# A change to a kernel

A Trainium2 kernel in raw Bass. Each change is traced through the code before it is run; then its result is given, and at the end why.

## The inputs

From the reference program:

~~~python
D_MODEL = 1024
BATCH = 1
SEQ = 512
DEPTH = 1
DEC_BATCH = 1
DEC_SEQ = 32
PAST_LEN = 1024
CHUNK = 64
N_META = 16
CONV_CH = 512
CONV_WIDTH = 31
SB_HEADS = 8
SB_HEAD_DIM = 64
SB_WIDTH = SB_HEADS * SB_HEAD_DIM
MIX_WIDTH = CONV_CH + SB_WIDTH
IN_WIDTH = 2 * CONV_CH + 3 * SB_WIDTH
Q_BLOCK = 128
N_GROUPS = 4
EXPERTS_PER_GROUP = 8
N_EXPERTS = N_GROUPS * EXPERTS_PER_GROUP
TOP_K = 2
D_EXPERT = 256
EPS = 1e-6
kernel_name = 'hymba_conformer_stickbreak_hmoe_stream'
_drawn_inputs = setup_inputs
def setup_inputs(seed: int = 0) -> dict:
    key = jax.random.key(seed)
    ks = jax.random.split(key, 24)
    f32 = jnp.float32
    nrm = lambda k, shape, s: jax.random.normal(k, shape, f32) * s
    return {
        'x_prompt': nrm(ks[0], (BATCH, SEQ, D_MODEL), 1.0),
        'x_sample': nrm(ks[1], (DEC_BATCH, DEC_SEQ, D_MODEL), 1.0),
        'cache_k': nrm(ks[2], (DEPTH, DEC_BATCH, PAST_LEN, SB_HEADS, SB_HEAD_DIM), 1.0),
        'cache_v': nrm(ks[3], (DEPTH, DEC_BATCH, PAST_LEN, SB_HEADS, SB_HEAD_DIM), 1.0),
        'cache_conv': nrm(ks[4], (DEPTH, DEC_BATCH, CONV_WIDTH - 1, CONV_CH), 0.5),
        'meta_tokens': nrm(ks[5], (N_META, D_MODEL), 1.0),
        'g_mix': 1.0 + nrm(ks[6], (DEPTH, D_MODEL), 0.02),
        'w_in': nrm(ks[7], (DEPTH, D_MODEL, IN_WIDTH), D_MODEL ** -0.5),
        'conv_w': nrm(ks[8], (DEPTH, CONV_WIDTH, CONV_CH), CONV_WIDTH ** -0.5),
        'conv_b': nrm(ks[9], (DEPTH, CONV_CH), 0.02),
        'conv_ln_g': 1.0 + nrm(ks[10], (DEPTH, CONV_CH), 0.02),
        'conv_ln_b': nrm(ks[11], (DEPTH, CONV_CH), 0.02),
        'g_sb': 1.0 + nrm(ks[12], (DEPTH, SB_WIDTH), 0.02),
        'w_out': nrm(ks[13], (DEPTH, MIX_WIDTH, D_MODEL), MIX_WIDTH ** -0.5),
        'g_ffn': 1.0 + nrm(ks[14], (DEPTH, D_MODEL), 0.02),
        'w_router_group': nrm(ks[15], (DEPTH, D_MODEL, N_GROUPS), D_MODEL ** -0.5),
        'b_router_group': nrm(ks[16], (DEPTH, N_GROUPS), 0.01),
        'w_router_expert': nrm(ks[17], (DEPTH, D_MODEL, N_EXPERTS), D_MODEL ** -0.5),
        'b_router_expert': nrm(ks[18], (DEPTH, N_EXPERTS), 0.01),
        'w_expert_in': nrm(ks[19], (DEPTH, N_EXPERTS, D_MODEL, 2 * D_EXPERT), D_MODEL ** -0.5),
        'w_expert_out': nrm(ks[20], (DEPTH, N_EXPERTS, D_EXPERT, D_MODEL), D_EXPERT ** -0.5),
        'g_final': 1.0 + nrm(ks[21], (D_MODEL,), 0.02),
    }
def setup_inputs(seed=0):
    import zlib
    import numpy as np
    out = dict(_drawn_inputs(seed))
    spreads = {}
    factors = {'conv_ln_b': 3.663,
     'g_ffn': 2.726,
     'b_router_group': 8.0,
     'b_router_expert': 4.091,
     'g_final': 2.749}
    for name, (base, spread) in spreads.items():
        noise = np.random.default_rng([zlib.crc32(name.encode()), seed]).standard_normal(out[name].shape)
        drawn = base * np.exp(spread * noise) if base else spread * noise
        out[name] = __import__('jax').numpy.asarray(drawn.astype(out[name].dtype))
    for name, factor in factors.items():
        out[name] = (out[name] * factor).astype(out[name].dtype)
    return out
~~~

## The kernel

This version passes the check below. Parts that the changes do not touch are left out, as marked.

~~~python
from contextlib import ExitStack
import concourse.bass as bass
from concourse import mybir
ALU = mybir.AluOpType
ACT = mybir.ActivationFunctionType
AX = mybir.AxisListType
F32 = mybir.dt.float32
F32R = mybir.dt.float32r
BF16 = mybir.dt.bfloat16
I32 = mybir.dt.int32
U32 = mybir.dt.uint32
P = 128
D = 1024
KD = D // P
# ... lines 15 to 20 left out
COLS = S0 + TS
HALF = COLS // 2
ROWS = [P, P, P, P, COLS - 4 * P]
NC = len(ROWS)
# ... lines 25 to 30 left out
NG, EPG, NE, FE = 4, 8, 32, 256
# ... lines 32 to 34 left out
PAIRS = NE // 2
# ... lines 36 to 49 left out
def build(nc, x_prompt, x_sample, cache_k, cache_v, cache_conv, meta, g_mix, w_in, conv_w, conv_b,
          ln_g, ln_b, g_sb, w_out, g_ffn, w_rg, b_rg, w_re, b_re, w_ei, w_eo, g_fin,
          y_p, y_s, nk_p, nv_p, ncv_p, nk_s, nv_s, ncv_s):
    with ExitStack() as ctx:
# ... lines 54 to 57 left out
        ps = ctx.enter_context(nc.psum_tensor("ps", [P, 8, 512], F32))
        x = sb("x", [P, NC, D])
        def sb_rounded(name, cols):
            with nc.sbuf_tensor(name, [P, cols], F32R) as t:
# ... lines 62 to 65 left out
        cw = sb("cw", [P, 8192])
# ... lines 67 to 75 left out
        ident = sb("ident", [P, P])
# ... lines 77 to 81 left out
        tril = sb("tril", [P, P], BF16)
        onesb = sb("onesb", [P, P], BF16)
# ... lines 84 to 89 left out
        bias36 = sb("bias36", [P, NG + NE])
# ... lines 91 to 93 left out
        h2t = [lowf[:, 4608 + 1024 * b:5632 + 1024 * b].rearrange("p (k t) -> p k t", k=KD) for b in range(2)]
# ... lines 95 to 136 left out
        h2 = [vflat[:, 0:1024], uflat[:, 0:1024]]
        gff = vflat[:, 1024:2048]
        sq2 = uflat[:, 1024:2048]
        wrt = vflat[:, 2048:2048 + KD * (NG + NE)].rearrange("p (k n) -> p k n", k=KD)
# ... lines 141 to 172 left out
        lg = vflat[:, 2336:2336 + NC * 36].rearrange("p (c n) -> p c n", c=NC)
        few32 = vflat[:, 2516:2516 + NE]
# ... lines 175 to 179 left out
        io32 = early(192, NE)
# ... lines 181 to 191 left out
        ecol = cwt[:, :, :].rearrange("p i j -> p (i j)")[:, TILE:TILE + NE]
# ... lines 193 to 196 left out
        ex = late(1312, NC * NE)
        tmp = late(1472, NC * 2 * NE)
# ... lines 199 to 201 left out
        cnt = sb("cnt", [1, NE + 1], I32)
# ... lines 203 to 211 left out
        h2_dram = nc.dram_tensor("h2_dram", (COLS, D), F32, kind="Internal").ap()
        tab_dram = nc.dram_tensor("tab_dram", (COLS * NE, 4), F32, kind="Internal").ap()
# ... lines 214 to 226 left out
        wi_rest_loaded = {e: sem(f"wi_rest_loaded{e}") for e in range(NE - 2 * HALVED, NE)}
# ... lines 228 to 282 left out
        res_done = sem("res_done")
        x2_ready = sem("x2_ready")
        ssq2_ready = sem("ssq2_ready")
        h2_ready = sem("h2_ready")
        h2_turned = sem("h2_turned")
        h2t_ready = sem("h2t_ready")
        logit_done = sem("logit_done")
        h2_stored = [sem(f"h2_stored{b}") for b in range(2)]
        gsub_ready = sem("gsub_ready")
        gexp_ready = sem("gexp_ready")
        picks_ready = sem("picks_ready")
        pos_done = sem("pos_done")
        at_ready = sem("at_ready")
        places_ready = sem("places_ready")
        entries_ready = sem("entries_ready")
# ... lines 298 to 329 left out
        y_loaded = [sem(f"y_loaded{c}") for c in range(NC)]
        gfn_loaded = sem("gfn_loaded")
        sum_ready = sem("sum_ready")
        ssq3_ready = sem("ssq3_ready")
        yo_ready = sem("yo_ready")
# ... lines 335 to 340 stand in the diff
        for unit, (q0, p0, blocks) in enumerate([(S0, 32, 9), (512, 0, 5)]):
            for n in range(blocks):
                own = n == 0
                b = blocks - 1 - n
                st = dict(unit=unit, n=HEADS * 32, first=own, last=n == blocks - 1,
# ... lines 346 to 350 left out
        for lst, bufs in ((few, cs_few), (many, cs)):
            for j, st in enumerate(lst):
# ... lines 353 to 359 left out
        for s, st in enumerate(steps):
# ... lines 361 to 365 left out
        for q, st in enumerate(order):
# ... lines 367 to 396 left out
        def each_further_tile(eng, tile, before=lambda: None):
            eng.wait_ge(ent_ready, 1)
            most = eng.value_load(cnt[0:1, NE:NE + 1], min_val=0, max_val=COLS)
            with eng.If(most > TILE):
# ... lines 401 to 403 left out
                with eng.Fori(0, NE) as e:
# ... lines 405 to 411 left out
        def _(sp):
# ... lines 413 to 415 left out
            for r, g in enumerate((g_mix, conv_b, ln_g, ln_b, g_sb)):
# ... lines 417 to 439 left out
            for j, lo in enumerate(starts):
# ... lines 441 to 471 left out
            def load_router():
                sp.wait_ge(av_done, NS)
                sp.dma_start(wrt[:, :, 0:NG], w_rg[0].rearrange("(p k) n -> p k n", p=P)).then_inc(router_loaded, 16)
                sp.dma_start(wrt[:, :, NG:], w_re[0].rearrange("(p k) n -> p k n", p=P)).then_inc(router_loaded, 16)
                sp.dma_start(gff, g_ffn[0:1].broadcast_to([P, D])).then_inc(router_loaded, 16)
                sp.dma_start(bias36[:, 0:NG], b_rg[0:1].broadcast_to([P, NG])).then_inc(router_loaded, 16)
                sp.dma_start(bias36[:, NG:], b_re[0:1].broadcast_to([P, NE])).then_inc(router_loaded, 16)
# ... lines 479 to 500 left out
            load_wi(3)
            load_wo(1)
            load_one_wo(5)
            store_small()
            sp.wait_ge(mixa_ready, NI)
# ... lines 506 to 520 stand in the diff
            sp.wait_ge(h2_stored[0], 16 * 3)
            sp.wait_ge(h2_stored[1], 16 * 2)
            sp.wait_ge(gsub_ready, 3)
            sp.wait_ge(gathered[0], 16)
            load_wi(5)
            load_one_wo(4)
# ... lines 527 to 552 left out
            def more(n, e, t):
                sp.wait_ge(more_free, n + 1)
                sp.dma_start(more_tab, tab_dram[bass.ds(t * (TILE * NE), TILE * NE), :].rearrange(
                    "(s m) f -> s m f", m=NE)[:, bass.ds((e % 2) * PAIRS + e // 2, 1), :].rearrange(
# ... lines 557 to 563 left out
            for c in range(NC):
                for k, dst in enumerate((y0[c], y1[c])):
                    lo = k * COLS + P * c
                    sp.dma_start(dst[0:ROWS[c], :], y_dram[lo:lo + ROWS[c], :]).then_inc(y_loaded[c], 16)
            for c in range(NC):
# ... lines 569 to 571 left out
                elif c < 4:
# ... lines 573 to 578 left out
        def _(pool):
# ... lines 580 to 587 left out
            const(pool.memset(ident[:, :], 1.0))
# ... lines 589 to 592 left out
            const(pool.memset(tril[:, :], 1.0))
            const(pool.memset(onesb[:, :], 1.0))
# ... lines 595 to 600 left out
            keep(ident[:, :], ALU.is_equal, 1)
# ... lines 602 to 604 left out
            keep(tril[:, :], ALU.is_gt, -1)
# ... lines 606 to 630 left out
            for q in range(NQ):
# ... lines 632 to 668 left out
                elif st["first"]:
# ... lines 670 to 678 left out
            pool.wait_ge(res_done, 1)
# ... lines 680 to 682 left out
            iota(io32, [[1, NE]])
            iota(colid, [[P, NC]], by_partition=1)
            iota(fall4, [[-1, NG]], base=NG)
            iota(iotile, [[32, 2], [1, 8], [8, 4]])
            iota(ecol, [[1, PAIRS], [PAIRS, 2]])
            pool.memset(lg[:, 4, :], 0.0).then_inc(zero_ready, 1)
            pool.memset(top8[:, 4, :], 0.0).then_inc(zero_ready, 1)
            pool.memset(pick[4], 0.0).then_inc(zero_ready, 1)
# ... lines 691 to 698 stand in the diff
            pool.wait_ge(tab_ready, 1)
            pool.wait_ge(h2_stored[0], 16 * 3)
            pool.wait_ge(h2_stored[1], 16 * 2)
            pool.wait_ge(zero_ready, EARLY_CONST + 3)
            def gather(g):
                b = g % ROW_BUFS
# ... lines 705 to 708 left out
                pool.indirect_dma_start(
                    out=xg[b], out_offset=None, in_=h2_dram,
# ... lines 711 to 742 left out
            def more(n, e, t):
# ... lines 744 to 749 left out
                pool.indirect_dma_start(
                    out=xg[0][0:TILE], out_offset=None, in_=h2_dram,
# ... lines 752 to 761 left out
            def table():
                for b in range(ROW_BUFS):
                    pool.wait_ge(scattered[b], 16 * len(range(b, PAIRS - 1, ROW_BUFS)))
                pool.memset(fill, BIGF).then_inc(pool_chain, 1)
                pool.wait_ge(pool_chain, 8)
                pool.dma_start(tab_dram.rearrange("(p r) f -> p (r f)", p=P), fill).then_inc(tab_filled, 16)
                pool.wait_ge(tab_filled, 16)
                for k in range(2):
                    for c in range(NC):
                        w = ROWS[c]
                        pool.indirect_dma_start(
                            out=tab_dram, out_offset=bass.IndirectOffsetOnAxis(ap=adr[k][0:w, c:c + 1].bitcast(U32), axis=0),
                            in_=ent[k][0:w, c, :], in_offset=None, bounds_check=COLS * NE - 1,
                            oob_is_err=False).then_inc(tab_stored, 16)
                pool.wait_ge(tab_stored, 16 * 2 * NC)
                pool.sem_inc(more_free, 1)
            each_further_tile(pool, more, table)
# ... lines 779 to 782 left out
        def _(pe):
            pe.wait_ge(const_ready, N_CONST)
            pe.wait_ge(vec_loaded, 16 * 5)
            pe.transpose(ps[:, 7, 0:24], vecrow[0:24, :], ident[0:24, 0:24]).then_inc(small_turned, 1)
            def turn_input(c):
# ... lines 788 to 791 left out
                pt = ps[:, 2 * (c % 2):2 * (c % 2) + 2, :].rearrange("p b (k t) -> p (b k) t", t=P)
                for k in range(KD):
                    mm = pe.transpose(pt[:, k, 0:w], h1[c % 2][0:w, P * k:P * k + P], ident[0:w, 0:w])
                mm.then_inc(h_turned, 1)
            def values(c, between):
                w, cols = ROWS[c], slice(P * c, P * c + ROWS[c])
                if c >= 2:
                    pe.wait_ge(v_ready, c - 1 if c < 4 else c)
                if c == 0:
                    pe.wait_ge(ht_ready, 1)
                    for k in range(KD):
# ... lines 803 to 806 left out
                        mm = pe.matmul(ps[:, 4, :], ht[:, k, cols], wv[:, k, :], start=k == 0, stop=k == KD - 1,
                                       skip_group_check=True)
                elif c < NC - 1:
                    pe.wait_ge(ht_hi_ready, ROUNDED_AT[c])
                    for m, (h, wts) in enumerate(((ht_hi, wv_hi), (ht_hi, wv_lo), (ht_lo, wv_hi))):
# ... lines 812 to 815 left out
                        for k in range(KD):
                            if c == 1 and m < 2 and k % 2 == 0:
                                pe.wait_ge((w_hi_ready, w_lo_ready)[m], k // 2 + 1)
                            mm = pe.matmul(ps[:, 4 + c % 2, :], h[:, k, cols], wts[:, k, :],
                                           start=m == 0 and k == 0, stop=m == 2 and k == KD - 1, skip_group_check=True)
                else:
                    pe.wait_ge(ht_ready, c + 1)
                    for k in range(KD):
                        for n in range(2):
                            mm = pe.matmul(ps[w * n:w * n + w, 4 + n, 0:CC // 2], ht[:, k, cols],
                                           wv[:, k, CC // 2 * n:CC // 2 * n + CC // 2], start=k == 0, stop=k == KD - 1,
                                           skip_group_check=True)
                mm.then_inc(v_done, 1)
            def spare(n):
                for _ in range(n):
                    pe.matmul(ps[:, 6, 0:P], ident[:, :], ident[:, :], start=True, stop=True)
# ... lines 832 to 838 left out
            for i in range(NI):
                mm = pe.transpose(ps[:, 7, 31 * i:31 * i + 31], convrow[0:TAPS, P * i:P * i + P], ident[0:TAPS, 0:TAPS])
            mm.then_inc(small_turned, 1)
            pe.wait_ge(hist_loaded, 16)
            for i in range(NI):
                mm = pe.transpose(ps[:, 6, 30 * i:30 * i + 30], histrow[0:HIST, P * i:P * i + P], ident[0:HIST, 0:HIST])
            mm.then_inc(small_turned, 1)
            values(NC - 1, None)
            def product(j, half, k, w, h, first, last):
                cols = slice(HALF * half, HALF * half + HALF)
                return pe.matmul(ps[:, proj_bank(j) + half, 0:HALF], w[:, k, :], h[:, k, cols], start=first, stop=last,
                                 skip_group_check=True)
# ... lines 851 to 864 left out
            for j in range(1, 16):
# ... lines 866 to 869 left out
                elif j == 3:
                    pe.wait_ge(small_ready, 3)
                elif 4 <= j < 12 and j % 2 == 0:
                    pe.wait_ge(sig_done, (j - 4) // 2 + 1)
                elif 4 <= j < 12:
                    pe.wait_ge(u_done, (j - 5) // 2 + 1)
                elif j >= 12:
                    pe.wait_ge(qk_done, j - 11)
                for half in range(2):
                    for k in range(KD):
                        for m, (w, h) in enumerate(((w_hi[j % HSLOTS], ht_hi), (w_hi[j % HSLOTS], ht_lo), (w_lo[j % WSLOTS], ht_hi))):
                            mm = product(j, half, k, w, h, k == 0 and m == 0, k == KD - 1 and m == 2)
                mm.then_inc(proj_done, 1)
            def turn_ck(n):
# ... lines 884 to 886 left out
                for i in range(NI):
                    mm = pe.transpose(ps[:, CK_BANK[n], P * i:P * i + P], ckraw[:, b, P * i:P * i + P], ident[:, :])
# ... lines 889 to 902 left out
            def scores(st):
# ... lines 904 to 907 left out
                if "pair" in st:
# ... lines 909 to 912 left out
                    for a in range(2):
                        mm = pe.matmul(ps[:, bank + a, 0:P], identb[:, :], negb[:, :], start=False, stop=True,
                                       skip_group_check=True)
# ... lines 916 to 919 left out
                for i in range(NI):
                    if st["own"]:
                        keys = kt[:, i, q0:q0 + 32]
                    elif st["unit"] == 0:
# ... lines 924 to 929 left out
                    mm = pe.matmul(z[r0:r1, 64 * i:64 * i + 64], keys, qpair[:, 1 - st["unit"], i, :],
                                   start=i == 0, stop=True, skip_group_check=True)
                if st["own"]:
                    mm = pe.matmul(z[r0:r1, 0:st["n"]], identb[r0:r1, r0:r1],
                                   negb[r0:r1, r0:r1].unsqueeze(1).broadcast_to([r1 - r0, HEADS, 32]),
                                   start=False, stop=True, skip_group_check=True)
                mm.then_inc(z_ready, 1)
            def reduce_later(st):
# ... lines 938 to 941 left out
                if "pair" in st:
                    bank, c0 = st["bank"], P * st["b"]
                    if not st["first"]:
                        for a in range(2):
                            pe.matmul(ps[:, bank + a, P:n], nones[:, :], st["old"][:, a, c0 + P:512], start=False, stop=True,
                                      skip_group_check=True)
                    for a in range(2):
                        mm = pe.matmul(ps[:, bank + a, 0:n], ntri[:, :], el[s % 3][:, a, 0:n], start=False, stop=True,
                                       skip_group_check=True)
                else:
                    if not st["first"]:
                        pe.matmul(ps[:, st["bank"], 0:n], nones[:, :], st["old"][:, 0:n], start=False, stop=True,
                                  skip_group_check=True)
                    mm = pe.matmul(scored(st), ntri[r0:r1, r0:r1], of_step(el[s % 3], st), start=False, stop=True,
                                   skip_group_check=True)
                mm.then_inc(zr_ready, 1)
            def weigh(st):
                s, w, b = st["s"], wt[st["s"] % 3], st["b"]
                r0, r1 = st["rows"]
                if "pair" in st:
                    if st["first"] and st["pair"]:
                        pe.wait_ge(o_ready, st["pair"])
                    elif st["first"]:
                        pe.wait_ge(ckt_ready[0], 1)
                    pe.wait_ge(w_ready, s + 1)
                    for a in range(2):
                        lo = P * st["pair"] + 64 * a
                        mm = pe.matmul(ps[64 * a:64 * a + 64, 0, P * b:512], v[:, b, lo:lo + 64], w[:, a, 0:st["n"]],
                                       start=st["first"], stop=True, skip_group_check=True)
                else:
                    pe.wait_ge(w_ready, s + 1)
                    for h in (0, 2, 4, 6, 1, 3, 5, 7):
                        if st["own"]:
                            vals = v[r0:r1, 4, 64 * h:64 * h + 64]
                        elif st["unit"] == 0:
# ... lines 977 to 984 left out
                        mm = pe.matmul(ps[p:p + 32, 1, n:n + 64], w[r0:r1, 0, 32 * h:32 * h + 32], vals,
                                       start=st["first"] and st["unit"] == 0 and h % 2 == 0, stop=True, skip_group_check=True)
# ... lines 987 to 1001 left out
            def turn_few():
                pe.wait_ge(onorm_ready, 1)
                for unit in range(2):
                    mm = pe.transpose(ps[:, order[MEAN_AT]["bank"] + unit, 320:320 + P], ot[:, P * unit:P * unit + P], ident[:, :])
                mm.then_inc(o_turned, 1)
            def head_sums(i):
# ... lines 1008 to 1010 left out
                elif i < 3:
                    pe.wait_ge(mixb_ready, i + 1)
                pe.matmul(ps[:, SUM_BANK[i], 0:512], headsum, osq[i % 2], start=True, stop=True).then_inc(osq_summed, 1)
            def turn_ko(c):
# ... lines 1015 to 1019 left out
                for i in range(NI):
                    mm = pe.transpose(ps[0:w, KO_BANK[c], P * i:P * i + P], kt[:, i, P * c:P * c + w], ident[:, :])
                mm.then_inc(ko_turned, 1)
            def turn_co():
                pe.wait_ge(mixb_ready, NC)
                for b, lo in enumerate((US - HIST, US + TS)):
                    for i in range(NI):
# ... lines 1027 to 1033 stand in the diff
                    if c == 0 or c == 1:
                        pe.wait_ge(mixa_ready if k < NI else mixb_ready, k + 1 if k < NI else k - 2)
                if w < P:
                    for k in ks:
                        for n in ns:
                            mm = pe.matmul(ps[w * n:w * n + w, OUT_BANK[c] + n, :], mixt[:, k, P * c:P * c + w],
                                           wout[:, k, 512 * n:512 * n + 512], start=k == LATE[0], stop=k == LATE[-1],
                                           skip_group_check=True)
                    mm.then_inc(res_done, 1)
                    return
                for n in ns:
                    for k in ks:
                        if n == ns[0]:
                            ready(k)
                        mm = pe.matmul(ps[0:w, OUT_BANK[c] + n, :], mixt[:, k, P * c:P * c + w],
                                       wout[:, k, 512 * n:512 * n + 512], start=k == LATE[0], stop=k == LATE[-1],
                                       skip_group_check=True)
                if ks[-1] == LATE[-1] and ns[-1] == 1:
                    mm.then_inc(res_done, 1)
            pe.wait_ge(v_ready, NC + 1)
            pe.wait_ge(qpair_ready, 1 + 2 * NI)
            for q in range(NQ + 3):
# ... lines 1056 to 1072 left out
                if q in NORM_AT:
                    head_sums(NORM_AT.index(q))
                if q == NQ + 1:
# ... lines 1076 to 1078 left out
                    project(0, LATE[0:2])
            pe.wait_ge(w_ready, NS)
            project(2, LATE[0:2], (0,))
            head_sums(3)
            project(2, LATE[0:2], (1,))
            pe.wait_ge(lnv_ready, 1)
            project(1, LATE[0:2])
            project(0, (6,))
            project(1, (6,))
            project(0, (7,))
# ... lines 1089 to 1121 stand in the diff
                pe.wait_ge(x2_ready, NC + 1)
                for c in range(NC):
                    w = ROWS[c]
                    mm = pe.matmul(ps[:, 5, 0:NE], onesb[0:w, :], mb[0:w, NE * c:NE * c + NE],
                                   start=c == 0, stop=c == NC - 1, skip_group_check=True)
# ... lines 1127 to 1142 stand in the diff
                for c in range(NC):
                    w = ROWS[c]
                    for half in range(2):
                        for k in range(2):
                            mm = pe.matmul(ps[TILE * half:TILE * half + TILE, 7, 0:PAIRS], place[c][0:w, k, :],
                                           gentry[c][0:w, k].rearrange("p (g h) -> p h g", h=2)[:, half],
                                           start=k == 0 and c == 0, stop=k == 1 and c == NC - 1, skip_group_check=True)
                mm.then_inc(gates_summed, 1)
            def busy(n):
                for _ in range(n):
                    pe.matmul(ps[:, 7, 0:P], ident[:, :], ident[:, :], start=True, stop=True)
            turn_co()
            project(0, LATE[4:])
            project(1, LATE[4:])
            turn_h2(0)
            project(2, LATE[2:], (0,))
            pe.wait_ge(x2_ready, 1)
            logits(0)
            turn_h2(1)
# ... lines 1162 to 1188 stand in the diff
                pe.wait_ge(gathered[g % ROW_BUFS], g // ROW_BUFS * 16 + 16)
                if g >= 1:
                    pe.wait_ge(xt_ready, g)
                for k in range(KD):
                    mm = pe.transpose(ps[:, k // 4, P * (k % 4):P * (k % 4) + P], xg[g % ROW_BUFS][:, P * k:P * k + P], ident[:, :])
                mm.then_inc(xg_turned, 1)
            def gate_up(g):
# ... lines 1196 to 1202 left out
                for k in range(KD):
# ... lines 1204 to 1209 left out
                    for half in range(2):
                        mm = pe.matmul(ps[TILE * half:TILE * half + TILE, gu_bank(g), :],
                                       xt[:, k, TILE * half:TILE * half + TILE], wi_at(2 * g + half, k),
                                       start=k == 0, stop=k == KD - 1, skip_group_check=True)
                mm.then_inc(gu_done, 1)
            def turn_act(g):
# ... lines 1216 to 1218 left out
                for k in range(2):
                    mm = pe.transpose(ps[:, 6, P * k:P * k + P], gact[:, P * k:P * k + P], ident[:, :])
                mm.then_inc(act_turned, 1)
            def down(g):
# ... lines 1223 to 1229 left out
                for m in range(2):
                    for k in range(2):
                        for half in range(2):
                            mm = pe.matmul(ps[TILE * half:TILE * half + TILE, 4 + m, :],
                                           gact_t[:, k, TILE * half:TILE * half + TILE],
                                           wo[(2 * g + half) % WO_SLOTS][:, k, 512 * m:512 * m + 512], start=k == 0, stop=k == 1,
                                           skip_group_check=True)
# ... lines 1237 to 1244 left out
            def more(n, e, t):
                pe.wait_ge(more_gathered, n * 16 + 16)
                pe.sem_inc(pe_passed, 1)
                for k in range(KD):
                    mm = pe.transpose(ps[:, k // 4, P * (k % 4):P * (k % 4) + TILE], xg[0][0:TILE, P * k:P * k + P],
                                      ident[0:TILE, 0:TILE])
# ... lines 1251 to 1259 left out
                for k in range(2):
                    mm = pe.transpose(ps[:, 6, P * k:P * k + TILE], gact[0:TILE, P * k:P * k + P],
                                      ident[0:TILE, 0:TILE])
# ... lines 1263 to 1274 left out
            def sum_in(c, n, lhs, rhs, first):
# ... lines 1276 to 1278 left out
                return pe.matmul(ps[lo:lo + w, b, :], lhs, rhs[:, 512 * n:512 * n + 512], start=first, stop=not first,
                                 skip_group_check=True)
            def residual_in(c):
                w = ROWS[c]
                for n in range(2):
                    sum_in(c, n, ident[0:w, 0:w], x[0:w, c, :], True)
            def rows_in(c):
# ... lines 1286 to 1288 left out
                if c == 4:
                    pe.wait_ge(y_loaded[4], 32)
                    for n in range(2):
                        mm = sum_in(4, n, ident[0:w, 0:w], y1[4][0:w, :], False)
                mm.then_inc(res_done, 1)
# ... lines 1294 to 1301 left out
            pe.wait_ge(places_ready, NC + 1)
# ... lines 1303 to 1310 left out
        def _(act):
# ... lines 1312 to 1319 left out
            def copy_v(c):
                w = ROWS[c]
                act.wait_ge(v_done, c + 1)
                if w == P:
                    act.copy(v[0:w, c, :], ps[0:w, 4 + c % 2, :]).then_inc(v_ready, 1)
                    return
                for n in range(2):
                    act.copy(v[0:w, c, CC // 2 * n:CC // 2 * n + CC // 2], ps[w * n:w * n + w, 4 + n, 0:CC // 2]).then_inc(v_ready, 1)
            act.wait_ge(small_turned, 1)
            act.copy(vt[:, :], ps[:, 7, 0:24]).then_inc(small_ready, 1)
            def upper_wv(q):
                act.wait_ge(wv_loaded[q], 16)
                act.copy(wv_hi[:, 2 * q:2 * q + 2, :], wv[:, 2 * q:2 * q + 2, :]).then_inc(w_hi_ready, 1)
            def upper(j):
# ... lines 1334 to 1336 left out
                act.copy(w_hi[j % HSLOTS], win[j % WSLOTS]).then_inc(w_hi_ready, 1)
# ... lines 1338 to 1351 left out
            act.copy(cwt[:, :, :], ps[:, 7, 0:NI * TAPS].rearrange("p (i j) -> p i j", i=NI)).then_inc(small_ready, 1)
            act.wait_ge(small_turned, 3)
            act.copy(u[:, :, US:US + HIST], ps[:, 6, 0:NI * HIST].rearrange("p (i j) -> p i j", i=NI)).then_inc(small_ready, 1)
# ... lines 1355 to 1375 left out
            def copy_ck(n):
                b = 7 - n
                act.wait_ge(ck_turned, n + 1)
                act.copy(ckt[:, :, P * b:P * b + P], ps[:, CK_BANK[n], :].rearrange("p (i t) -> p i t", i=NI)).then_inc(ckt_ready[0], 1)
# ... lines 1380 to 1416 left out
            for q in range(NQ + 2):
# ... lines 1418 to 1423 left out
                if q - 1 in NORM_AT[0:2]:
                    head_roots(NORM_AT.index(q - 1))
            ln_roots()
            head_roots(2)
            head_roots(3)
            for i in range(NI):
                act.wait_ge(norm_ready, i + 1)
                act.activation(mixt[:, i, :], yc[:, i, :], ACT.Silu, bias=vt[:, 16 + i:17 + i],
# ... lines 1432 to 1452 stand in the diff
            sumsq_x2(1)
# ... lines 1454 to 1464 stand in the diff
            act.activation(ex, ex, ACT.Exp).then_inc(gexp_ready, 1)
            def silu(g):
                act.wait_ge(gu_done, g + 1)
                if g >= 1:
                    act.wait_ge(act_turned, g)
# ... lines 1470 to 1499 left out
        def _(dve):
# ... lines 1501 to 1504 left out
            def link(ins):
                chain[0] += 1
                ins.then_inc(dve_chain, 1)
                dve.wait_ge(dve_chain, chain[0])
# ... lines 1509 to 1520 left out
            def copy_ht(c):
                w = ROWS[c]
                dve.wait_ge(h_turned, c + 1)
                pt = ps[:, 2 * (c % 2):2 * (c % 2) + 2, :].rearrange("p b (k t) -> p (b k) t", t=P)
                dve.tensor_tensor(ht[:, :, P * c:P * c + w], pt[:, :, 0:w],
# ... lines 1526 to 1528 left out
            def high_part(c):
                cols = slice(P * c, P * c + ROWS[c])
                dve.wait_ge(ht_ready, c + 1)
                dve.tensor_copy(ht_hi[:, :, cols], ht[:, :, cols]).then_inc(ht_hi_ready, 1)
            def low_part(c):
                cols = slice(P * c, P * c + ROWS[c])
# ... lines 1535 to 1537 left out
                dve.tensor_tensor(ht_lo[:, :, cols], ht[:, :, cols], ht_hi[:, :, cols].bitcast(F32), ALU.subtract).then_inc(ht_lo_ready, 1)
# ... lines 1539 to 1695 left out
            for q in range(NQ + 2):
                if q - 3 in pair_end:
                    pair_out(pair_end.index(q - 3))
# ... lines 1699 to 1711 left out
                if q - 3 in pair_end:
                    head_squares(pair_end.index(q - 3))
# ... lines 1714 to 1736 left out
            normed(3)
            copy_co(0)
            copy_co(1)
            def wide(t, n):
                return t.unsqueeze(2).broadcast_to([P, NC, n])
            def c3(t):
# ... lines 1743 to 1786 stand in the diff
                link(dve.tensor_scalar(gother[0:w], gscore[0:w], gfirst[0:w], 1.0, ALU.is_equal, ALU.subtract))
                le3 = lge.rearrange("p (g e) -> p g e", g=NG)
                link(dve.scalar_tensor_tensor(le3, gother[0:w].unsqueeze(2).broadcast_to([w, NG, EPG]), -NEG, le3,
                                              ALU.mult, ALU.add))
                link(dve.max(top8[0:w, c, :], lge))
                link(dve.max_index(at8[0:w, :], top8[0:w, c, :], lge))
                link(dve.tensor_scalar(picked[0:w, :], at8[0:w, 0:2], beyond[0:w, c:c + 1], None, ALU.add))
                link(dve.tensor_tensor(pick[c][0:w], io32[0:w].unsqueeze(1).broadcast_to([w, 2, NE]),
                                       picked[0:w].unsqueeze(2).broadcast_to([w, 2, NE]), ALU.is_equal))
# ... lines 1796 to 1803 stand in the diff
                        ins = dve.tensor_reduce(at[0:w, c, k:k + 1], few32[0:w], AX.X, ALU.add)
                        if k == 0:
                            link(ins)
                else:
                    t = tmp[0:w, 0:2 * NE].rearrange("p (k e) -> p k e", k=2)
# ... lines 1809 to 1815 stand in the diff
                                  at[0:w, c, :].unsqueeze(2).broadcast_to([w, 2, TILE]), ALU.is_equal).then_inc(places_ready, 1)
            def entries(c):
                w = ROWS[c]
                dve.tensor_tensor(entry[c][0:w], pick[c][0:w].unsqueeze(2).broadcast_to([w, 2, 2, NE]),
                                  low2[0:w, c].unsqueeze(3).broadcast_to([w, 2, 2, NE]), ALU.mult).then_inc(entries_ready, 1)
            dve.wait_ge(router_loaded, 16 * 5)
            residual(0)
# ... lines 1823 to 1826 left out
            link(dve.tensor_scalar(low2[:, :, 1, 1], low2[:, :, 1, 1], float(COLS), None, ALU.add))
            normed_h2(0)
            residual(1)
            normed_h2(1)
            residual(2)
            normed_h2(2)
# ... lines 1833 to 1856 stand in the diff
            g12 = sm[:, 40:40 + 2 * NC].rearrange("p (c k) -> p c k", c=NC)
            dve.tensor_tensor(e2, m2, m1, ALU.subtract).then_inc(gsub_ready, 1)
            dve.tensor_tensor(c3(ex), lg[:, :, NG:NG + NE], m1.unsqueeze(2).broadcast_to([P, NC, NE]), ALU.subtract).then_inc(gsub_ready, 1)
            dve.wait_ge(tab_summed, 1)
            sums2 = ps[:, 6, 0:2 * PAIRS].rearrange("p (f g) -> p g f", f=2)
# ... lines 1862 to 1874 left out
            for c in range(NC):
                w = ROWS[c]
                dve.tensor_tensor(gentry[c][0:w], pick[c][0:w], g12[0:w, c, :].unsqueeze(2).broadcast_to([w, 2, NE]),
                                  ALU.mult).then_inc(gentry_ready, 1)
            def further_tiles():
# ... lines 1880 to 1885 left out
                for c in range(NC):
                    link(dve.tensor_tensor(t5[:, c], pick[c], ecol.unsqueeze(1).broadcast_to([P, 2, NE]), ALU.mult))
                ad = sm[:, 50:60].rearrange("p (c k) -> p c k", c=NC)
                link(dve.tensor_reduce(ad, t5, AX.X, ALU.add))
                link(dve.scalar_tensor_tensor(ad, at, float(NE), ad, ALU.mult, ALU.add))
                for k in range(2):
                    link(dve.tensor_tensor(adr[k], ad[:, :, k], beyond, ALU.add))
                dve.wait_ge(pos_done, NC + 1)
                link(dve.tensor_reduce(sm[0:1, 60:61], ps[0:1, 5, 0:NE], AX.X, ALU.max))
                link(dve.tensor_copy(cnt[:, 0:NE], ps[0:1, 5, 0:NE]))
                dve.tensor_copy(cnt[:, NE:NE + 1], sm[0:1, 60:61]).then_inc(ent_ready, 1)
# ... lines 1897 to 1931 left out
            dve.tensor_tensor(pick15, tokens, tab[:, PAIRS - 1, 0:1].broadcast_to([P, COLS]), ALU.is_equal).then_inc(places_ready, 1)
# ... lines 1933 to 1938 left out
            def add_experts(c):
                w = ROWS[c]
                dve.wait_ge(res_done, NC + c + 1)
# ... lines 1942 to 1945 left out
                for n in range(2):
                    cols = slice(512 * n, 512 * n + 512)
                    ins = dve.tensor_tensor(x[0:w, c, cols], y0[c][0:w, cols], ps[w * n:w * n + w, range(8)[sum_banks[c]][n], :], ALU.add)
# ... lines 1949 to 1985 left out
def kernel(**inputs):
# ... lines 1987 to 1996 left out
    for i, shape in enumerate(_OUTS):
# ... lines 1998 to 2000 left out
    return tuple(r.results[0][f"out_{i}"] for i in range(len(_OUTS)))
~~~

## The check

Each version is built for the chip and then run in the instruction-level simulator with its race detector on. The run must end, and the outputs must be finite and agree with the reference within bounds. A version can fail by a data race, a semaphore race, a deadlock, NaN or inf, wrong values, a read of memory that it has not written, or a refusal by the build. The simulator fills memory that was never written with NaN and refuses most reads of bytes that still belong to an earlier tile.

## Change 1, to the kernel above

~~~diff
--- before.py
+++ after.py
@@ -335,6 +335,9 @@
         yo_stored = sem("yo_stored")
         lnr_done = sem("lnr_done")
         lnv_ready = sem("lnv_ready")
+        ORDER = (0, 1, 2, 4, 3)
+        TURN = tuple(ORDER.index(c) for c in range(NC))
+        X2_AT = (1, 2, 3, 6, 5)
         N_CONST = 16
         EARLY_CONST = 9
         few, many = [], []
@@ -506,15 +509,15 @@
             sp.wait_ge(mixb_ready, NC)
             sp.wait_ge(small_stored, 16 * 8)
             load_wi(0)
-            for c in range(NC):
-                if c == 4:
+            for s, c in enumerate(ORDER):
+                if s == 4:
                     sp.wait_ge(res_done, NC)
                     load_wi(4)
-                sp.wait_ge(h2_ready, c + 1)
-                sp.dma_start(h2_dram[P * c:P * c + ROWS[c], :], h2[c % 2][0:ROWS[c], :]).then_inc(h2_stored[c % 2], 16)
-                if c == 1:
+                sp.wait_ge(h2_ready, s + 1)
+                sp.dma_start(h2_dram[P * c:P * c + ROWS[c], :], h2[s % 2][0:ROWS[c], :]).then_inc(h2_stored[s % 2], 16)
+                if s == 1:
                     load_wi(1)
-                elif c == 2:
+                elif s == 2:
                     load_wo(0)
             load_wi(6)
             sp.wait_ge(logit_done, NC)
@@ -691,8 +694,8 @@
             pool.memset(early(258, NC + 2 * NC), 0.0).then_inc(zero_ready, 1)
             pool.memset(ent[0], 0.0).then_inc(zero_ready, 1)
             pool.memset(ent[1], 0.0).then_inc(zero_ready, 1)
-            for c in range(NC):
-                if c == 4:
+            for c in ORDER:
+                if c == ORDER[-1]:
                     pool.wait_ge(res_done, NC)
                     pool.memset(cw[:, 0:1024 * ROW_BUFS], 0.0).then_inc(zero_ready, 1)
                 root(stat[0:ROWS[c], 32 + c:33 + c])
@@ -1027,7 +1030,7 @@
                         mm = pe.transpose(ps[0:HIST, b, P * i:P * i + P], u[:, i, lo:lo + HIST], ident[:, :])
                     mm.then_inc(co_turned, 1)
             LATE = (4, 5, 6, 7, 0, 1, 2, 3)
-            OUT_BANK = (4, 6, 2, 6, 2)
+            OUT_BANK = (4, 6, 2, 2, 6)
             def project(c, ks, ns=(0, 1)):
                 w = ROWS[c]
                 def ready(k):
@@ -1089,33 +1092,34 @@
             project(1, (7,))
             def turn_h2(c):
                 w = ROWS[c]
-                pe.wait_ge(h2_ready, c + 1)
-                if c >= 1:
-                    pe.wait_ge(h2t_ready, c)
+                s = TURN[c]
+                pe.wait_ge(h2_ready, s + 1)
+                if s >= 1:
+                    pe.wait_ge(h2t_ready, s)
                 else:
                     pe.wait_ge(co_ready, 2)
                 pt = ps[:, 0:2, :].rearrange("p b (k t) -> p (b k) t", t=P)
                 for k in range(KD):
-                    mm = pe.transpose(pt[:, k, 0:w], h2[c % 2][0:w, P * k:P * k + P], ident[0:w, 0:w])
+                    mm = pe.transpose(pt[:, k, 0:w], h2[s % 2][0:w, P * k:P * k + P], ident[0:w, 0:w])
                 mm.then_inc(h2_turned, 1)
             def logits(c):
                 if c == 0:
                     pe.wait_ge(router_loaded, 16 * 5)
                     pe.wait_ge(mixb_ready, NC)
-                if c >= 2:
-                    pe.wait_ge(at_ready, c - 1)
-                w = ROWS[c]
-                pe.wait_ge(h2t_ready, c + 1)
+                s, w = TURN[c], ROWS[c]
+                if s >= 2:
+                    pe.wait_ge(at_ready, s - 1)
+                pe.wait_ge(h2t_ready, s + 1)
                 for k in range(KD):
-                    mm = pe.matmul(ps[0:w, 4 + c % 2, 0:36], h2t[c % 2][:, k, 0:w], wrt[:, k, :],
+                    mm = pe.matmul(ps[0:w, 4 + s % 2, 0:36], h2t[s % 2][:, k, 0:w], wrt[:, k, :],
                                    start=k == 0, stop=k == KD - 1, skip_group_check=True)
                 mm.then_inc(logit_done, 1)
             def positions(c):
-                w = ROWS[c]
-                pe.wait_ge(picks_ready, c + 1)
-                for a in range(c + 1):
+                s, w = TURN[c], ROWS[c]
+                pe.wait_ge(picks_ready, s + 1)
+                for a in ORDER[0:s + 1]:
                     r = ROWS[a]
-                    mm = pe.matmul(ps[0:w, 4 + c % 2, 64:64 + NE], (tril if a == c else onesb)[0:r, 0:w],
+                    mm = pe.matmul(ps[0:w, 4 + s % 2, 64:64 + NE], (tril if a == c else onesb)[0:r, 0:w],
                                    mb[0:r, NE * a:NE * a + NE], start=a == 0, stop=a == c, skip_group_check=True)
                 mm.then_inc(pos_done, 1)
             def totals():
@@ -1127,16 +1131,16 @@
                 mm.then_inc(pos_done, 1)
             def table(c):
                 w = ROWS[c]
-                pe.wait_ge(places_ready, c + 1)
-                pe.wait_ge(entries_ready, c + 1)
+                pe.wait_ge(places_ready, TURN[c] + 1)
+                pe.wait_ge(entries_ready, TURN[c] + 1)
                 if c == 0:
-                    pe.wait_ge(x2_ready, 4)
+                    pe.wait_ge(x2_ready, X2_AT[4])
                 for half in range(2):
                     for k in range(2):
                         mm = pe.matmul(ps[TILE * half:TILE * half + TILE, 6, 0:2 * PAIRS], place[c][0:w, k, :],
                                        entry[c][0:w, k].rearrange("p f (g h) -> p h f g", h=2)[:, half],
-                                       start=k == 0 and c == 0, stop=k == 1 and c == NC - 1, skip_group_check=True)
-                if c == NC - 1:
+                                       start=k == 0 and c == 0, stop=k == 1 and c == ORDER[-1], skip_group_check=True)
+                if c == ORDER[-1]:
                     mm.then_inc(tab_summed, 1)
             def gate_table():
                 pe.wait_ge(gentry_ready, NC)
@@ -1162,27 +1166,29 @@
             project(2, LATE[2:], (1,))
             logits(1)
             pe.wait_ge(x2_ready, 2)
-            project(3, LATE, (0,))
+            project(4, LATE)
             turn_h2(2)
             positions(0)
-            project(3, LATE, (1,))
             positions(1)
             logits(2)
             pe.wait_ge(x2_ready, 3)
-            project(4, LATE)
-            turn_h2(3)
+            project(3, LATE[0:4], (0,))
+            turn_h2(4)
+            project(3, LATE[4:], (0,))
             positions(2)
-            pe.wait_ge(x2_ready, 4)
-            busy(6)
-            logits(3)
-            turn_h2(4)
             logits(4)
-            positions(3)
+            project(3, LATE[0:6], (1,))
+            positions(4)
+            project(3, LATE[6:], (1,))
             for c in range(2):
                 table(c)
-            positions(4)
-            for c in range(2, NC):
+            busy(6)
+            turn_h2(3)
+            logits(3)
+            for c in (2, 4):
                 table(c)
+            positions(3)
+            table(3)
             totals()
             busy(WARM)
             def turn(g):
@@ -1432,21 +1438,22 @@
                                scale=vt[:, 12 + i:13 + i]).then_inc(mixa_ready, 1)
             def copy_h2t(c):
                 w = ROWS[c]
-                act.wait_ge(h2_turned, c + 1)
-                if c >= 2:
-                    act.wait_ge(logit_done, c - 1)
-                act.copy(h2t[c % 2][:, :, 0:w],
+                s = TURN[c]
+                act.wait_ge(h2_turned, s + 1)
+                if s >= 2:
+                    act.wait_ge(logit_done, s - 1)
+                act.copy(h2t[s % 2][:, :, 0:w],
                          ps[:, 0:2, :].rearrange("p b (k t) -> p (b k) t", t=P)[:, :, 0:w]).then_inc(h2t_ready, 1)
             def sumsq_x2(c):
                 w = ROWS[c]
-                act.wait_ge(x2_ready, c + 1)
+                act.wait_ge(x2_ready, 4 if c == 4 else X2_AT[c])
                 if c >= 1:
-                    act.wait_ge(ssq2_ready, c)
+                    act.wait_ge(ssq2_ready, 3 if c == 4 else X2_AT[c] - 1)
                 if w == P:
                     square_sum(sq2[0:w, :], x[0:w, c, :], stat[0:w, 8 + c:9 + c]).then_inc(ssq2_ready, 1)
                     return
                 square_sum(sq2[0:w, 0:512], x[0:w, c, 0:512], stat[0:w, 8 + c:9 + c]).then_inc(ssq2_ready, 1)
-                act.wait_ge(x2_ready, NC + 1)
+                act.wait_ge(x2_ready, X2_AT[4])
                 square_sum(sq2[0:w, 512:1024], x[0:w, c, 512:1024], stat[0:w, 45:46]).then_inc(ssq2_ready, 1)
             act.preload_act_table_set("natural_log_exp_and_others")
             sumsq_x2(0)
@@ -1454,11 +1461,11 @@
             copy_h2t(0)
             copy_h2t(1)
             sumsq_x2(2)
+            sumsq_x2(4)
             copy_h2t(2)
+            copy_h2t(4)
             sumsq_x2(3)
-            sumsq_x2(4)
             copy_h2t(3)
-            copy_h2t(4)
             act.wait_ge(gsub_ready, 3)
             act.activation(gex, gex, ACT.Exp).then_inc(gexp_ready, 1)
             act.activation(sm[:, 15:20], sm[:, 15:20], ACT.Exp).then_inc(gexp_ready, 1)
@@ -1743,44 +1750,43 @@
                 return t.rearrange("p (c n) -> p c n", c=NC)
             def residual(c):
                 w = ROWS[c]
-                dve.wait_ge(res_done, c + 1)
+                dve.wait_ge(res_done, TURN[c] + 1)
                 if w == P:
                     dve.tensor_tensor(x[0:w, c, :].rearrange("p (a n) -> p a n", a=2), x[0:w, c, :].rearrange("p (a n) -> p a n", a=2),
-                                      ps[0:w, (4, 6, 2, 6)[c]:(6, 8, 4, 8)[c], :], ALU.add).then_inc(x2_ready, 1)
+                                      ps[0:w, (4, 6, 2, 2)[c]:(6, 8, 4, 4)[c], :], ALU.add).then_inc(x2_ready, 1)
                 else:
                     for n in range(2):
                         cols = slice(512 * n, 512 * n + 512)
-                        dve.tensor_tensor(x[0:w, c, cols], x[0:w, c, cols], ps[w * n:w * n + w, 2 + n, :], ALU.add).then_inc(x2_ready, 1)
+                        dve.tensor_tensor(x[0:w, c, cols], x[0:w, c, cols], ps[w * n:w * n + w, 6 + n, :], ALU.add).then_inc(x2_ready, 1)
             def normed_h2(c):
                 w = ROWS[c]
-                h = h2[c % 2][0:w, :]
-                if c >= 2:
-                    dve.wait_ge(h2_turned, c - 1)
-                    dve.wait_ge(h2_stored[c % 2], 16 * (c // 2))
+                s = TURN[c]
+                h = h2[s % 2][0:w, :]
+                if s >= 2:
+                    dve.wait_ge(h2_turned, s - 1)
+                    dve.wait_ge(h2_stored[s % 2], 16 * (s // 2))
                 def times_gain(ks):
                     return dve.tensor_tensor(h.rearrange("p (k q) -> p k q", k=KD)[:, ks], by_partition(x[0:w, c, :], KD)[:, ks],
                                              by_partition(gff[0:w, :], KD)[:, ks], ALU.mult)
-                dve.wait_ge(x2_ready, c + 1 if w == P else NC + 1)
+                dve.wait_ge(x2_ready, X2_AT[c])
                 link(times_gain(slice(0, KD // 2)))
-                dve.wait_ge(ssq2_ready, c + 1)
+                dve.wait_ge(ssq2_ready, 4 if c == 4 else X2_AT[c])
                 if w == P:
                     dve.tensor_scalar(stat[0:w, 32 + c:33 + c], stat[0:w, 8 + c:9 + c], 1.0 / D, EPS, ALU.mult, ALU.add).then_inc(var_ready, 1)
                 else:
                     link(dve.tensor_scalar(stat[0:w, 8 + c:9 + c], stat[0:w, 8 + c:9 + c], 1.0 / D, EPS, ALU.mult, ALU.add))
-                    dve.wait_ge(ssq2_ready, c + 2)
+                    dve.wait_ge(ssq2_ready, X2_AT[4])
                     dve.scalar_tensor_tensor(stat[0:w, 32 + c:33 + c], stat[0:w, 45:46], 1.0 / D, stat[0:w, 8 + c:9 + c],
                                              ALU.mult, ALU.add).then_inc(var_ready, 1)
                 link(times_gain(slice(KD // 2, KD)))
-                if c == NC - 1:
-                    place_at(2)
                 rooted[0] += 1
                 dve.wait_ge(rstd_ready, rooted[0])
                 dve.tensor_scalar(h, h, stat[0:w, 32 + c:33 + c], None, ALU.mult).then_inc(h2_ready, 1)
             def choose(c):
                 w = ROWS[c]
                 lgg, lge = lg[0:w, c, 0:NG], lg[0:w, c, NG:NG + NE]
-                dve.wait_ge(logit_done, c + 1)
-                link(dve.tensor_tensor(lg[0:w, c, :], ps[0:w, 4 + c % 2, 0:36], bias36[0:w, :], ALU.add))
+                dve.wait_ge(logit_done, TURN[c] + 1)
+                link(dve.tensor_tensor(lg[0:w, c, :], ps[0:w, 4 + TURN[c] % 2, 0:36], bias36[0:w, :], ALU.add))
                 link(dve.tensor_reduce(gmax[0:w, c:c + 1], lgg, AX.X, ALU.max))
                 link(dve.scalar_tensor_tensor(gscore[0:w], lgg, gmax[0:w, c:c + 1], fall4[0:w], ALU.is_equal, ALU.mult))
                 link(dve.tensor_reduce(gfirst[0:w], gscore[0:w], AX.X, ALU.max))
@@ -1796,8 +1802,8 @@
                 dve.tensor_tensor(mb[0:w, NE * c:NE * c + NE], pick[c][0:w, 0, :], pick[c][0:w, 1, :], ALU.add).then_inc(picks_ready, 1)
             def place_at(c):
                 w = ROWS[c]
-                dve.wait_ge(pos_done, c + 1)
-                pos = ps[0:w, 4 + c % 2, 64:64 + NE]
+                dve.wait_ge(pos_done, TURN[c] + 1)
+                pos = ps[0:w, 4 + TURN[c] % 2, 64:64 + NE]
                 if c < 2:
                     for k in range(2):
                         link(dve.tensor_tensor(few32[0:w], pos, pick[c][0:w, k, :], ALU.mult))
@@ -1809,7 +1815,7 @@
                     link(dve.tensor_tensor(t, pos.unsqueeze(1).broadcast_to([w, 2, NE]), pick[c][0:w], ALU.mult))
                     ins = dve.tensor_reduce(at[0:w, c, :], t, AX.X, ALU.add)
                 ins.then_inc(at_ready, 1)
-                dve.wait_ge(at_ready, c + 1)
+                dve.wait_ge(at_ready, TURN[c] + 1)
             def places(c):
                 w = ROWS[c]
                 dve.tensor_tensor(place[c][0:w], iotile[0:w].unsqueeze(1).broadcast_to([w, 2, TILE]),
@@ -1833,24 +1839,25 @@
             choose(0)
             choose(1)
             place_at(0)
-            residual(3)
+            residual(4)
             place_at(1)
-            normed_h2(3)
+            normed_h2(4)
             choose(2)
-            residual(4)
-            normed_h2(4)
-            choose(3)
             for c in range(2):
                 places(c)
                 entries(c)
+            place_at(2)
             choose(4)
-            place_at(3)
-            for c in range(2, 4):
+            place_at(4)
+            residual(3)
+            normed_h2(3)
+            for c in (2, 4):
                 places(c)
                 entries(c)
-            entries(4)
-            place_at(4)
-            places(4)
+            choose(3)
+            entries(3)
+            place_at(3)
+            places(3)
             dve.tensor_tensor(c3(gex), lg[:, :, 0:NG], wide(gmax, NG), ALU.subtract).then_inc(gsub_ready, 1)
             m1, m2 = top8[:, :, 0], top8[:, :, 1]
             gsum, esum, t0, e2, pg, p1, p2 = (sm[:, 5 * k:5 * k + 5] for k in range(7))
~~~

### Trace

1. Hunks in order.
 - Constants: `ORDER` (0,1,2,4,3), `TURN` (0,1,2,4,3), `X2_AT` (1,2,3,6,5).
 - SP: `h2_dram` stores by turn s, buffer `h2[s % 2]`, semaphores `h2_stored`.
 - Pool: roots in `ORDER`; the `cw` memset is tied to chunk 3.
 - PE: `OUT_BANK` puts chunk 3 in banks 2,3 and chunk 4 in 6,7. Router banks become `4 + s % 2`. `positions` sums over `ORDER`. The sequence is rearranged, with `project(3)` split in four.
 - ACT: `copy_h2t`, `sumsq_x2` counts and order.
 - DVE: `residual`, `normed_h2`, `choose`, `place_at` counts. `place_at(2)` leaves `normed_h2`. `places(0..1)`, `entries(0..1)`, `place_at(2)` and `place_at(4)` now precede `residual(3)`.

2. Do `res_done` and `x2_ready` match the new order? PE ends projections 0,1,2,4,3, so `res_done` is 1,2,3,4,5. `residual(4)` waits 4 and `residual(3)` waits 5. `x2_ready` goes 1,2,3, then 4 and 5 from the two halves of chunk 4, then 6. `X2_AT[4]` = 5 and `X2_AT[3]` = 6 agree.

3. Does `ssq2_ready` agree? ACT runs 0,1,2,4,3: counts 1,2,3, then 4,5, then 6. `sumsq_x2(4)` waits `x2_ready` 4 and `ssq2_ready` 3, then `x2_ready` 5. `normed_h2(4)` waits 4 and later `X2_AT[4]` = 5; `normed_h2(3)` waits 6. Pool roots and `rooted[0]` both run 0,1,2,4,3. These counts close.

4. Are the h2 slots safe? Turns 0,2,4 use `h2[0]`, turns 1,3 use `h2[1]`. Turn 3 (chunk 4) waits `h2_turned` 2 and `h2_stored[1]` 16; turn 4 (chunk 3) waits `h2_turned` 3 and `h2_stored[0]` 32. The final totals of 48 and 32 match the gather's waits. For h2t, turn 4 waits `logit_done` 3, after turn 2 read `h2t[0]`.

5. Do projection banks collide? `project(4)` writes 6,7 after `x2_ready` 2, so `residual(1)` has read them. `project(3)` writes 2,3 after `x2_ready` 3, so `residual(2)` has read them. Each bank's first k is `LATE[0]` = 4 and its last is 3, whichever way the calls are split. The transposes, logits and positions in between use 0,1,4,5, so no `start` clears these sums. `table(0)` in bank 6 waits `x2_ready` 5, and `busy(6)` in bank 7 follows it, so `residual(4)` is finished there.

6. Do the router banks collide? `logits(4)` is turn 3 in bank 5 and waits `at_ready` 2, which is `place_at(1)`. `logits(3)` is turn 4 in bank 4 and waits `at_ready` 3, which is `place_at(2)`. `positions(3)` sums ones over 0,1,2,4 and `tril` on 3, still giving distinct places. Each `positions` waits for its own pick. `totals` in bank 5 follows `table(3)`, which needs work that DVE does after `place_at(4)`.

7. Is there a cycle? `logits(2)` needs `copy_h2t(2)`, which ACT does after `sumsq_x2(4)`, which needs `residual(4)`, after `place_at(0)`, which needs `positions(0)`; PE issues that earlier. `residual(3)` needs all of `project(3)`, whose calls sit behind `logits(4)` and `positions(4)`; DVE reaches `choose(4)` and `place_at(4)` first. `logits(3)` precedes `table(2)`, and DVE's `choose(3)` comes after places 2 and 4. No cycle appears.

8. What waits went with the moved DVE work? Formerly `residual(4)` waited `res_done` 5, and only afterwards came `place_at(2)` (inside `normed_h2(4)`), `places(0)` and `entries(0)`. Thus all of these writes followed the end of every projection. Now only `residual(4)` with `res_done` 4 precedes `places(0)`, `entries(0)`, `place_at(2)` and `place_at(4)`; `res_done` 5 comes later, in `residual(3)`.

9. What memory do they write? For c >= 2, `place_at` writes `t = tmp[0:w, 0:2 * NE]`, and `tmp = late(1472, NC * 2 * NE)`. For c < 2 it writes `few32`, in `vflat`. The c < 2 branch does the multiply and reduce once per k, which is longer work for the same result. The sensible reading is that `late` was not free yet for chunks 0 and 1: in the old order both ran before `res_done` 5, chunk 2 after it. The split `if c < 2` is unchanged.

10. Is `late` still read then? Its base is left out. Sizes give a clue: five `place` blocks of 2 * 64 and five `entry` blocks of 4 * 32 are 1280 columns, close below `ex` at 1312, so they plausibly share `late`. Pool's `cw[:, 0:1024 * ROW_BUFS]` memset also waits `res_done` `NC`, and `cw` at 8192 columns is the size of `wout` (8 * 1024). `mixt` at 8 * 576 = 4608 columns is what would precede `h2t` at `lowf` 4608. Either home for `late` is read by every `project`.

11. Does another wait order it? `place_at(2)` waits `pos_done` 3. PE's `positions(2)` follows `project(3, LATE[4:], (0,))`, but `project(3, LATE[0:6], (1,))` and `project(3, LATE[6:], (1,))` come after. Those read `mixt[:, k, 384:512]` for all k, and the second half of `wout`. `places(0)` and `entries(0)` have even less: `choose(2)` behind `logits(2)`, before all of `project(3)`. The Trainium skill states that engines run in parallel and are ordered only by semaphores. So DVE writes into `late` would be unordered with PE reads of the projection operands.

12. Remaining places. Pool's zeroing of `lg[:, 4, :]`, `top8[:, 4, :]` and `pick[4]` must precede `choose(4)`; the wait lies in left-out lines before the loop and did not move. The `cw` memset and `load_wi(4)` keep their `res_done` `NC` wait. `table`'s stop on chunk 3 matches `tab_summed`.

13. Weighing. Counters, banks and order close everywhere. The open place is the lost `res_done` 5 ahead of the DVE writes into `late`; the unchanged `c < 2` split points to a region not free before it. The base of `late` is left out, so doubt remains, but the forecast is a data race between DVE's early placement writes and `project(3)`'s reads.

Verdict before the run: it fails with a data race (chance of passing: 36 in 100).

### Result

The version failed with a data race.

~~~text
RaceCondition: Single-core race (core 0)
WRITE(cw) without proper synchronization with prior op READ(cw) which is PE instruction #1477, but this WRITE is only synchronized with PE instructions through #1462.
Prior Instruction I-2731 :  PE Matmult out=[dt.float32@ps_set+1024:[[4096, 128], [1, 512]]] in=[dt.float32@cw_set+2048:[[8192, 128], [1, 512]], dt.float32@low_set+1536:[[14256, 128], [1, 128]]] start_tensor_calc=False stop_tensor_calc=False tile_size=(128, 128) tile_position=(0, 0) 
Current Instruction I-5150 : DVE TensorTensor out=[dt.float32@cw_set+2048:[[8192, 128], [1, 128]]] in=[dt.float32@cwt_set:[[124, 128], [0, 2], [1, 64]], dt.float32@low_set+14223:[[14256, 128], [1, 2], [0, 64]]] op=AluOpType.is_equal  update:S[places_ready]++1
~~~

## Trying a fix

Step 11 found this: PE #1477 reads `cw` at 2048 with `mixt` at 1536 (2 * 576 + 384) into bank 2, `project(3)` with k = 2; DVE's `places` write follows no `res_done` 5. `place_at(2)` and `place_at(4)` likely share it. `choose(4)` must stay ahead, because `positions(4)` needs it.

~~~diff
--- before.py
+++ after.py
@@ -1844,11 +1844,11 @@
             normed_h2(4)
             choose(2)
+            choose(4)
+            residual(3)
             for c in range(2):
                 places(c)
                 entries(c)
             place_at(2)
-            choose(4)
             place_at(4)
-            residual(3)
             normed_h2(3)
             for c in (2, 4):
~~~

`residual(3)` waits for `res_done` 5, so the placement writes now follow every projection read. No cycle forms: `logits(4)` needs only `at_ready` 2, and `choose(4)` still releases `positions(4)` before the last part of `project(3)`. `table(0)` and `logits(3)` come after that on PE. The counts of `at_ready`, `picks_ready` and `places_ready` keep their order. The remaining risk is a second fault in left-out lines that this race hid, which weighs little. Chance of passing: 85 in 100.

The patched version passed the check.

The pass confirms that the new DVE order breaks no count and makes no cycle. The patched version was not run on a chip. The order is real, so it cures the fault. The overlap of `places`, `entries`, `place_at(2)` and `place_at(4)` with `project(3)` is given up. Moving `place_at` rested on left-out lines and was not tested alone. "needs only `at_ready` 2" is false: `logits(4)` also waits `h2t_ready` 4.

## Why change 1 failed

A write into a reused buffer must be ordered after every earlier read of the bytes it overwrites. Before `places(0)`, DVE's latest wait on PE is `logit_done` 3 in `choose(2)`, which covers PE through the end of `logits(2)`, #1462. Four matmuls, the eight transposes of `turn_h2(4)` and k=0,1,2 follow: 15, giving #1477. Before the change, the wait in `residual(4)` protected these lines.

A chip could be harmed too: the Trainium skill says engines are ordered only by semaphores, so DVE could overwrite `wout` before PE reads it.

The trace in hindsight. Steps 8 and 11 decided it: the lost `res_done` 5, and the early writes left unordered with the reads of `project(3)`.

Step 7 is false in "whose calls sit behind `logits(4)` and `positions(4)`": the two `(0,)` calls precede `logits(4)`, and only the last call follows `positions(4)`. Its no-cycle finding was not what failed.

Steps 9 and 10 rested on left-out buffer bases and a guess from sizes. The message settles that a `place` block lies in `cw` over `wout`. Where `tmp` and `entry` lie is shown by no message, and the patched version moved all these writes together, so whether `place_at(2)`'s write to `tmp` was exposed too stays open.

To carry over. When chunks of a pipeline are reordered, check which instruction carried the wait that frees a reused buffer, here `res_done` 5 for `cw`, and that every write over bytes read before it is still ordered after those reads, by that wait or by another that covers them.
